# A change to a kernel

A Trainium2 kernel in raw Bass. Each change is traced through the code before it is run; then its result is given, and at the end why.

## The inputs

From the reference program:

~~~python
D_MODEL = 1024
BATCH = 1
SEQ = 256
DEPTH = 1
HEAD_DIM = 64
DSA_HEADS = 16
DSA_KV_DIM = 64
IDX_HEADS = 8
IDX_DIM = 32
DSA_TOPK = 256
NSA_HEADS = 16
NSA_KV_HEADS = 2
NSA_GROUP = NSA_HEADS // NSA_KV_HEADS
CMP_BLOCK = 32
CMP_STRIDE = 16
SEL_BLOCK = 64
SEL_TOPN = 4
WINDOW = 512
SSD_INNER = 2 * D_MODEL
SSD_HEAD_DIM = 64
SSD_HEADS = SSD_INNER // SSD_HEAD_DIM
SSD_GROUPS = 4
SSD_HPG = SSD_HEADS // SSD_GROUPS
SSD_STATE = 128
SSD_CONV_DIM = SSD_INNER + 2 * SSD_GROUPS * SSD_STATE
CONV_WIDTH = 4
SSD_CHUNK = 128
D_FF = 4 * D_MODEL
Q_BLOCK = 128
EPS = 1e-6
NEG = -1e30
IN_SPLITS = (DSA_HEADS * HEAD_DIM, DSA_KV_DIM, DSA_KV_DIM, IDX_HEADS * IDX_DIM, IDX_DIM, IDX_HEADS,
             NSA_HEADS * HEAD_DIM, 6 * NSA_KV_HEADS * HEAD_DIM, 3 * NSA_HEADS,
             SSD_INNER, SSD_CONV_DIM, SSD_HEADS, 3 * D_MODEL)
D_IN = sum(IN_SPLITS)
DEPTH_2 = 2
EPS_RMS = 1e-6
EPS_LN = 1e-5
W_CONV = D_MODEL
CONV_K = 31
W_POOL = D_MODEL
POOL_WINDOWS = (2, 4, 8, 16)
def setup_inputs(seed=0):
    out = dict(first_inputs(seed))
    for name, value in second_inputs(seed + 1).items():
        if name != "x":
            out[name + "_2"] = value
    return out
def setup_inputs(seed=0):
    import zlib
    import numpy as np
    out = dict(_drawn_inputs(seed))
    spreads = {}
    factors = {'dsa_q_norm': 8.0,
     'dsa_k_norm': 8.0,
     'nsa_q_norm': 8.0,
     'nsa_k_norm': 8.0,
     'nsa_cmp_pos': 8.0,
     'ssd_conv_b': 3.809,
     'ssd_d': 6.833,
     'ssd_norm_g': 5.202,
     'norm2_g': 3.207,
     'norm_even_2': 7.798,
     'conv_a_b_2': 61.642,
     'ln_a_g_2': 64.0,
     'ln_a_b_2': 64.0,
     'pool_b_2': 31.372,
     'pool_scale_2': 2.826,
     'norm_odd_2': 39.04,
     'conv_c_b_2': 36.08,
     'b_rg_2': 195.674,
     'b_ig_2': 64.0,
     'final_norm_2': 23.088}
    for name, (base, spread) in spreads.items():
        noise = np.random.default_rng([zlib.crc32(name.encode()), seed]).standard_normal(out[name].shape)
        drawn = base * np.exp(spread * noise) if base else spread * noise
        out[name] = jnp.asarray(drawn.astype(out[name].dtype))
    for name, factor in factors.items():
        out[name] = (out[name] * factor).astype(out[name].dtype)
    return out
~~~

## The kernel

This version passes the check below. Parts that the changes do not touch are left out, as marked.

~~~python
from contextlib import ExitStack
import concourse.bass as bass
from concourse import mybir
F32 = mybir.dt.float32
F32R = mybir.dt.float32r
ALU = mybir.AluOpType
ACT = mybir.ActivationFunctionType
AX = mybir.AxisListType
P = 128
S = 256
NT = S // P
D = 1024
KD = D // P
HD = 64
NEG = -1e30
MARK = -3e38
TOPK = 64
SCALE = HD ** -0.5
N_CMP = 15
SSD_H = 32
FFC = 4 * D // P
LRU_H = 12
CONV_K = 31
WINDOWS = (2, 4, 8, 16)
RING = 5
HIS = 3
AHEAD = 2
TOK = 408
TOK_IW, TOK_NG, TOK_DT, TOK_DV, TOK_VS, TOK_VW = 0, 8, 56, 88, 152, 280
COLUMNS = [("norm1", 8), ("dq_g", 1), ("dk_g", 1), ("nq_g", 1), ("nk_g", 3), ("cmp_pos", 64),
# ... lines 31 to 38 left out
NCOLS = _n
PHASES = [("iq", 2, 8), ("ik", 1, 8), ("dk", 1, 8), ("kc", 1, 8), ("vc", 1, 8), ("ks", 1, 8), ("kw", 1, 8),
# ... lines 41 to 44 left out
ON_VECTOR = {"br_dsa", "br_nsa", "br_ssd", "ff1", "xr"}
TOKENS = {"w_out": 4, "ff2": 16, "even_yb": 4, "even_ya": 4, "odd_out": 6}
TOKEN_TAG = {"w_out": "mix", "ff2": "ff", "even_yb": "yb", "even_ya": "ya", "odd_out": "ly"}
CLOSES = {1: "w_out", 2: "ff2", 3: "even_ya", 4: "odd_out"}
ON_POOL = {"ly": 9, "ya": 6}
TWICE = {"xbc", "sz", "a_gate", "b_gate", "gate", "pool"}
LATE_TAG = {"iq": "h0u", "ik": "h0u", "dk": "h0u", "kc": "h0u", "vc": "h0u", "ks": "h0u", "kw": "h0u", "val_glu": "h2u"}
HEAD = [("job", "iq", 0), ("job", "iq", 1), ("job", "ik", 0), ("job", "dk", 0), ("job", "kc", 0), ("job", "vc", 0),
        ("job", "ks", 0), ("job", "kw", 0)]
LATE = HEAD + [("job", "val_glu", j) for j in range(6)]
GAIN = {"h0u": "norm1", "y": "ssd_g", "h1": "norm2", "h2u": "even_g", "h3u": "odd_g"}
TURNED = {"h1": 1, "h2u": 2, "h3u": 3}
HF_ROUND = {0: 0, 2: 1, 3: 2}
PLAIN = {"b_val", "pool"}
XT, HH, HL, DQ, NQ, SZ, XB, MGA, MGB, XD = 0, 8, 16, 24, 32, 40, 56, 80, 88, 96
KCP, DK, KC, VC, KS, KW = 40, 44, 45, 46, 47, 48
WTOK, HF0 = 56, 69
WCMP = 80
RL, IDX = 96, 100
IQ, IKZ = 112, 114
XW, HST = 112, 116
HF = 116
FFH, FFL, FFR, FFS = 24, 56, 88, 92
UB, VA, TA, AC, GA, GB, BV, DP, YA, YB, YAL, YBL, SQ = 24, 33, 41, 49, 57, 65, 73, 82, 90, 98, 106, 33, 114
XC, U2, WG, H3L, GG, LA, W1, H3H, LYH, LYL = 24, 36, 48, 84, 60, 72, 96, 108, 36, 72
ARENA = 124
def opening(steps):
    out, at = [], 0
# ... lines 73 to 86 left out
    def token_parts(name):
        n = TOKENS[name]
        return [(u, t) for u in range(n) for t in range(NT)]
# ... lines 90 to 188 left out
    at = 0
# ... lines 190 to 312 left out
        if s[1] not in PLAIN:
            splits.setdefault(("units", u) if u < AHEAD else starts[u - AHEAD], []).append(("wsplit", u))
    final = []
    for s in out:
        final += splits.get(s, []) + [s]
    out = final
    assert len(set(out)) == len(out)
    return out
def psum_tenants(steps):
    turns = {"proj": [], "score": [], "turn": [], "pv": [], "mean": []}
    where = {}
    def add(group, key, readers):
        where[key] = (group, len(turns[group]))
        turns[group].append(readers)
    for s in steps:
        k = s[0]
        if k == "job":
            add("proj", s, "D" if s[1] in ON_VECTOR else "AD" if s[1] in TWICE or s[1] == "val_glu" and s[2] % 2 else "A")
        elif k == "tm" and s[3] == 0:
            add("proj", ("out", s[1], s[2], s[4]), "D")
        elif k == "xt" and s[3] == 0:
            for b in (2 * s[2], 2 * s[2] + 1):
                add("turn" if b == 0 else "pv" if b == 1 else "score", ("xT", s[1], b), "A" if s[1] > 1 else "")
        elif k == "bcast":
            add("mean", ("norm", s[1]), "A")
        elif k in ("tok", "cmp_mm", "idx", "st"):
            add("score", s, "A")
        elif k in ("sA", "pA", "cbt"):
            add("score", s, "D")
        elif k == "rgi":
            add("score", s, "AD")
        elif k == "qm":
            if s[1] == 0:
                add("mean", ("qroot",), "A")
        elif k == "uA":
            add("score", s, "A")
        elif k in ("vcmp", "pT", "sB", "btr"):
            add("turn", s, "A")
        elif k == "xtr":
            add("turn", s, "D")
        elif k == "sC" and (s[1] < 16 or s[1] % 2 == 1):
            add("pv", s, "A")
        elif k == "uB":
            add("pv", s, "D")
        elif k in ("norm", "acum", "ynorm"):
            add("mean", s, "A")
        elif k == "qsq":
            add("pv", s, "A")
        elif k == "lns" and s[1] == 0:
            add("mean", ("ln",), "D")
        elif k == "lnv":
            add("mean", s, "A")
    return where, turns
def program(nc, x_t, x_tok, w_stream, w_tok, w_cmp, w_rgi, cols, rows, g_rows, out):
    steps = schedule()
# ... lines 368 to 370 left out
    at, milestone, used, filled_at = 0, 0, {}, {}
# ... lines 372 to 393 left out
    with ExitStack() as ctx:
        def sb(name, shape):
            return ctx.enter_context(nc.sbuf_tensor(name, shape, F32))
        def psum(name, shape):
            return ctx.enter_context(nc.psum_tensor(name, shape, F32))
        sems = {}
        def sem(name):
            if name not in sems:
                sems[name] = ctx.enter_context(nc.semaphore(name))
            return sems[name]
        def under(name, shape, back):
            return nc.alloc_sbuf_tensor_at(name, shape, F32R, offset=nc.sbuf_base - back)
# ... lines 406 to 409 left out
        ring_hi = ctx.enter_context(nc.sbuf_tensor("ring_hi", [P, HIS, 8, P], F32R))
        par = sb("par", [P, NCOLS])
        row = sb("row", [P, 2 * SSD_H])
# ... lines 413 to 427 left out
        rq = sb("rq", [P, 64])
        nrq = sb("nrq", [P, 64])
        pct = arena[:, IQ:IQ + 4, :].rearrange("p (t c) s -> p t (c s)", t=NT)
        bmt = kk_d[:, :, :].rearrange("p a s -> p (a s)").rearrange("p (g n) -> p g n", g=4)
        cbt = kk_s[:, :, :, :].rearrange("p t a s -> p t (a s)")
        caus = sb("caus", [P, NT, S])
        dmask = arena[:, IDX + 2:IDX + 4, :]
# ... lines 435 to 451 left out
        srow = sb("srow", [P, 4, 8])
# ... lines 453 to 456 left out
        bank = {"proj": [psum(f"p_proj{i}", [P, 512]) for i in range(3)],
                "score": [psum(f"p_score{i}", [P, 512]) for i in range(2)],
                "turn": [psum("p_turn", [P, 512])]}
# ... lines 460 to 463 left out
        filled = {g: sem(f"{g}_filled") for g in turns}
        gate_reads = [sum("D" in r for r in turns["proj"][:where[s][1] + 1]) for s in steps
                      if s[0] == "job" and s[1] in ("sz", "a_gate", "b_gate", "gate")]
        read = {(g, e): sem(f"{g}_read_{'act' if e == 'A' else 'dve'}") for g in turns for e in "AD"}
        w_in = [sem(f"w_in{i}") for i in range(RING)]
        def A(c, n=1):
            return arena[:, c, :] if n == 1 else arena[:, c:c + n, :]
        def R(c):
            return arena_r[c // 4][:, c % 4, :]
        def flat(c, n):
            return arena[:, c:c + n, :].rearrange("p c s -> p (c s)")
# ... lines 475 to 483 left out
        def col(name, i=0):
            return par[:, AT[name] + i:AT[name] + i + 1]
        def gate_of(j):
            if j < 16:
                return A((MGA if j < 8 else MGB) + j % 8)
            return [kk_w[:, 0, 0, :], kk_w[:, 0, 1, :], kk_w[:, 1, 0, :], kk_w[:, 1, 1, :],
                    caus[:, 0, :], caus[:, 1, :], sqb[:, 1, :], root[:, 1, :]][j - 16]
        def ln_gate(c):
            return (bank["score"] + bank["turn"] + bank["pv"])[c % 4][:, 0:S]
        def lru_sum(h):
            at = (bank["turn"] + bank["pv"] + bank["score"])[h // 2 % 4]
            return at[:, S * (h % 2):S * (h % 2) + S]
        def slot(key):
            g, n = where[key]
            return bank[g][n % slots[g]][:, 0:256 if g == "mean" else 512]
        def turn(key):
            return where[key][1]
        def x_at(half, t):
            return sbuf_s[:, 2 * t + half, :]
        def turned(q, c):
            return slot(("xT", q, 2 * (c // 4) + c % 2))[:, S * (c // 2 % 2):S * (c // 2 % 2) + S]
        def stat(q, what, n=1, at=0):
            k = 8 * q + {"sum": 0, "mean": 4, "inv": 6}[what] + at
            return small[:, k:k + n]
        def out_at(half, t):
            return flat(HF + 4 * t + 2 * half, 2)
        def readers_done(eng, key):
            g, n = where[key]
            prev = n - slots[g]
            if prev >= 0:
                for e in turns[g][prev]:
                    eng.wait_ge(read[g, e], sum(e in r for r in turns[g][:prev + 1]))
        def was_read(eng, key, reader="A"):
            g, n = where[key]
            eng.wait_ge(read[g, reader], sum(reader in r for r in turns[g][:n + 1]))
# ... lines 519 to 533 left out
        def source_count(tag, c):
            return c + 1 + (8 * HF_ROUND[int(tag[1])] if tag[0] == "h" else 0)
# ... lines 536 to 540 left out
        def on_gpsimd(u):
            if unit_of[u] in ("br_dsa", "dq", "nq", "val_glu", "b_gate", "a_gate", "even_yb", "xr"):
                return True
            if unit_of[u] == "iq":
                return hi_turn[u] == 1
            if unit_of[u] in ("xbc", "gate"):
                return hi_turn[u] % 3 > 0
            return hi_turn[u] % 2 == 0
# ... lines 549 to 552 left out
        def remainder(eng, u):
            eng.wait_ge(sem("w_hi_ready"), hi_turn[u])
            return eng.tensor_tensor(ring_lo[:, u % RING, :, :].rearrange("p k n -> p (k n)"),
                                     ring[:, u % RING, :, :].rearrange("p k n -> p (k n)"),
                                     ring_hi[:, hi_slot[u], :, :].rearrange("p k n -> p (k n)").bitcast(F32),
                                     ALU.subtract)
        def part_remainder(eng, tag, c):
            src, hi, lo, _, _ = parts[tag]
            eng.wait_ge(sem(f"hi_{tag}"), c + 1)
            return eng.tensor_tensor(lo(c), src(c), hi(c).bitcast(F32), ALU.subtract)
        qn = [(A(DK), S, 52), (A(KS), S, 54), (A(KW), S, 55),
              (kcr[:, 0, :, :].rearrange("p g n -> p (g n)"), 64, 53)]
        def soft(i):
            if i < 16:
                return i // 8, i % 8, kk_d[:, :, :], DQ, dmask, TOK_DV, None
            u, kind = (i - 16) // 2, (i - 16) % 2
            t, c = u // 8, u % 8
            g = c // 4
            kk = (kk_w if kind else kk_s)[:, g, :, :]
            return t, c, kk, NQ, caus, (TOK_VW if kind else TOK_VS) + 64 * g, kind + 1
        CONSTS, ZEROS, IKZ_ZEROS = 5 + 4 * 16, 21, 17
        SMALL_ZEROS = 14
# ... lines 575 to 606 left out
            def note(semaphore):
                n = str(semaphore.name)
                counts[n] = counts.get(n, 0) + 1
                last[:] = [semaphore, counts[n]]
            def settle():
                if last:
                    pool.wait_ge(*last)
                    last.clear()
            def link(ins):
                ins.then_inc(sem("pool_chain"), 1)
                note(sem("pool_chain"))
                settle()
            n = [0]
            def const(ins):
                ins.then_inc(consts, 1)
                note(consts)
                n[0] += 1
# ... lines 624 to 717 left out
        def _(act):
            act.dma_start(row[:, :], rows).then_inc(sem("row_in"), 16)
            counts, last = {}, []
            def note(semaphore):
                n = str(semaphore.name)
                counts[n] = counts.get(n, 0) + 1
                last[:] = [semaphore, counts[n]]
            def settle():
                if last:
                    act.wait_ge(*last)
                    last.clear()
            def link(ins):
                ins.then_inc(sem("act_chain"), 1)
                note(sem("act_chain"))
                settle()
            def take(key):
                act.wait_ge(filled[where[key][0]], turn(key) + 1)
                return slot(key)
# ... lines 736 to 738 left out
            for s in steps:
# ... lines 740 to 744 left out
                if k == "norm":
                    ps = take(s)
                    act.activation(root[:, 0, :], ps, ACT.Sqrt, bias=small[:, 0:1]).then_inc(read["mean", "A"], 1); note(read["mean", "A"])
                elif k == "sq":
                    _, q, fh, t = s
                    was_read(act, ("out", CLOSES[q], fh, t), "D")
                    act.activation(sbuf_t[:, t, :], x_at(fh, t), ACT.Square, accum_out=stat(q, "sum", 1, 2 * t + fh))\
                        .then_inc(sem("ss_ready"), 1); note(sem("ss_ready"))
                    if q == 3 and fh == 0 and t == 0:
# ... lines 754 to 766 left out
                elif k == "spread":
                    ps = take(("norm", s[1]))
                    act.activation(rinv[:, :], ps, ACT.Copy).then_inc(read["mean", "A"], 1); note(read["mean", "A"])
                elif k == "fin":
# ... lines 771 to 779 left out
                elif k == "tok":
                    ps = take(s)
                    act.activation(tok[:, s[1], :], ps[:, 0:TOK], ACT.Copy).then_inc(read["score", "A"], 1); note(read["score", "A"])
                elif k == "softplus":
# ... lines 784 to 790 left out
                elif k == "acum":
                    ps = take(s)
                    act.activation(ac[:, :], ps[:, 0:96], ACT.Copy).then_inc(read["mean", "A"], 1); note(read["mean", "A"])
                    act.wait_ge(sem("decarg_ready"), 1)
                    act.activation(dec[:, :], dec[:, :], ACT.Exp).then_inc(sem("dec_ready"), 1); note(sem("dec_ready"))
                elif k == "cmp_mm":
                    ps = take(s)
                    k_cmp, v_cmp = [ps[0:64, 256 * v:256 * v + 2 * N_CMP].rearrange("p (g n) -> p g n", g=2)
                                    for v in range(2)]
# ... lines 800 to 804 left out
                elif k == "qsq":
                    i = s[1]
                    ps = take(s)
                    act.activation(root[:, i % 2, 0:qn[i][1]], ps[:, 0:qn[i][1]], ACT.Sqrt, bias=small[:, 0:1])\
                        .then_inc(read["pv", "A"], 1); note(read["pv", "A"])
                elif k == "idx":
                    i = s[1]
                    kl = P * (i // 4 + 1)
                    ps = take(s).rearrange("p (h k) -> p h k", h=2)[:, :, 0:kl]
                    if i >= 2:
                        act.wait_ge(sem("rl_used"), i - 1)
                    act.activation(arena[:, RL + 2 * (i % 2):RL + 2 * (i % 2) + 2, 0:kl], ps, ACT.Relu)\
                        .then_inc(read["score", "A"], 1); note(read["score", "A"])
                elif k == "vcmp":
                    ps = take(s)
                    for b in range(2):
                        for g in range(2):
                            for h in range(2):
                                r = 32 * (2 * b + h)
                                ins = act.activation(vcl[r:r + N_CMP, 2 * b + g, 64 * h:64 * h + 64],
                                                     ps[32 * g:32 * g + N_CMP, 0:64], ACT.Copy)
                    ins.then_inc(read["turn", "A"], 1); note(read["turn", "A"])
                elif k == "qroot":
                    ps = take(s)
                    act.activation(root[:, 0, 0:64], ps[:, 0:64], ACT.Sqrt, bias=small[:, 0:1])\
                        .then_inc(read["mean", "A"], 1); note(read["mean", "A"])
                elif k == "pA":
                    t = s[1]
                    act.wait_ge(sem("carg_ready"), t + 1)
                    act.activation(ec[:, :, 0:N_CMP], ec[:, :, 0:N_CMP], ACT.Exp, scale=SCALE)\
                        .then_inc(sem("ce_ready"), 1); note(sem("ce_ready"))
                elif k == "pT":
                    act.activation(pct[:, s[1], :], take(s), ACT.Copy).then_inc(read["turn", "A"], 1)
                elif k == "sE":
                    i = s[1]
                    t = soft(i)[0]
                    kl = P * (t + 1)
                    was_read(act, ("sA", i), "D")
                    for h in range(2):
                        p = sbuf_s[:, i % 4, 256 * h:256 * h + kl]
                        ins = act.activation(p, p, ACT.Exp, bias=srow[:, i % 4, 2 + h:3 + h], scale=-1.0,
                                             accum_out=srow[:, i % 4, 4 + h:5 + h])
                    ins.then_inc(sem("e_ready"), 1); note(sem("e_ready"))
                elif k == "sB":
                    i = s[1]
                    t = soft(i)[0]
                    ps = take(s)
                    if i >= 2:
                        act.wait_ge(sem("pv_done"), i - 1)
                    act.activation(sbuf_t[:, i % 2, 0:256 * (t + 1)], ps[:, 0:256 * (t + 1)], ACT.Copy)\
                        .then_inc(read["turn", "A"], 1); note(read["turn", "A"])
                elif k == "sC" and s in where:
                    i = s[1]
                    t, c, _, q, _, _, _ = soft(i)
                    act.wait_ge(sem("pv_done"), i + 1)
                    act.activation(A(q + c)[:, P * t:P * t + P], slot(s)[:, 0:P], ACT.Copy)\
                        .then_inc(read["pv", "A"], 1); note(read["pv", "A"])
                elif k == "xsilu":
                    j = s[1]
                    was_read(act, ("job", "xbc", j), "D")
                    if j >= 1:
                        act.wait_ge(sem("silu_done"), j)
                    act.activation(xth, A(XB + j), ACT.Tanh).then_inc(sem("xtanh"), 1); note(sem("xtanh"))
                elif k == "btr":
                    ps = take(s)
                    act.activation(bmt[:, :, :].rearrange("p g n -> p (g n)"), ps, ACT.Copy)\
                        .then_inc(read["turn", "A"], 1); note(read["turn", "A"])
                elif k == "st":
                    g = s[1]
                    ps = take(s)
                    act.activation(hst[:, 512 * g:512 * g + 512], ps, ACT.Copy).then_inc(read["score", "A"], 1); note(read["score", "A"])
                elif k == "uE":
                    i = s[1]
                    t, hq = i // 8, i % 8
                    ps = take(("uA", i))
                    l = sbuf_s[:, i % 4, :]
                    act.wait_ge(sem("pv_done"), 48 + max(i - 3, 0))
# ... lines 882 to 900 left out
                elif k == "split":
# ... lines 902 to 913 left out
                    elif tag in TURNED:
                        if c < 4:
                            act.wait_ge(sem("xt_done"), TURNED[tag])
                        else:
                            take(("xT", TURNED[tag], 2 + c % 2))
                        if c % 4 >= 2:
                            act.wait_ge(sem(f"lo_{tag}"), c - 1)
# ... lines 921 to 929 left out
                elif k == "ynorm":
                    ps = take(s)
                    act.activation(root[:, 0, :], ps, ACT.Sqrt, bias=small[:, 3:4], scale=0.5).then_inc(read["mean", "A"], 1); note(read["mean", "A"])
                elif k == "lsq":
# ... lines 934 to 936 left out
                elif k == "lnv":
                    ps = take(s)
                    act.activation(root[:, 0, :], ps, ACT.Sqrt, bias=small[:, 1:2]).then_inc(read["mean", "A"], 1); note(read["mean", "A"])
                elif k == "lnout":
# ... lines 941 to 989 left out
                elif k == "rgi":
                    h = s[1]
                    ps = take(s)
                    rg, ig = ps[:, 0:S], ps[:, S:2 * S]
                    act.activation(rg, rg, ACT.Tanh, bias=half[:, 16 + h:17 + h], scale=0.5)
# ... lines 995 to 1001 left out
                elif k == "job" and s[1] not in ON_VECTOR:
# ... lines 1003 to 1006 left out
                        act.wait_ge(filled["proj"], filled_at[s])
                    ps = slot(s)[:, 0:S]
                    done = read["proj", "A"]
                    if name == "pool":
                        act.activation(ps, ps, ACT.Identity, bias=half[:, 56 + j:57 + j],
                                       scale=col("pool_s", j)).then_inc(done, 1); note(done)
                    elif name == "iq":
                        act.activation(A(IQ + j), ps, ACT.Copy).then_inc(done, 1); note(done)
                    elif name == "ik":
                        act.wait_ge(sem("zeros"), IKZ_ZEROS)
                        for a in range(4):
                            ins = act.activation(ikz[32 * a:32 * a + 32, a, :], ps[32 * a:32 * a + 32, :], ACT.Copy)
                        ins.then_inc(done, 1); note(done)
                    elif name in ("dk", "kc", "vc", "ks", "kw"):
                        to = {"dk": DK, "kc": KC, "vc": VC, "ks": KS, "kw": KW}[name]
                        act.activation(A(to), ps, ACT.Copy).then_inc(done, 1); note(done)
                    elif name in ("dq", "nq"):
                        n = j if name == "dq" else 8 + j
                        act.activation(A((DQ if name == "dq" else NQ) + j), ps, ACT.Copy)
                        if n >= 2:
                            act.wait_ge(sem("qm_done"), n - 1)
                        act.activation(sqb[:, n % 2, :], ps, ACT.Square).then_inc(done, 1); note(done)
                    elif name == "xbc":
                        act.activation(A(XB + j), ps, ACT.Identity, scale=half[:, 64 + 4 * j + 3:65 + 4 * j + 3],
                                       bias=col("ssd_cb", j)).then_inc(done, 1); note(done)
                    elif name == "mg":
                        if j >= 16:
                            was_read(act, ("sA", 47), "D")
                        act.activation(gate_of(j), ps, ACT.Tanh, scale=0.5).then_inc(done, 1); note(done)
                    elif name == "val_glu":
                        c = j // 2
                        if j % 2 == 0:
                            act.activation(A(VA + c), ps, ACT.Copy, scale=0.5).then_inc(done, 1); note(done)
                        else:
                            act.activation(ps, ps, ACT.Tanh, scale=0.5).then_inc(done, 1); note(done)
                    elif name == "b_val":
                        if j == 0:
                            act.wait_ge(sem("pads_ready"), 2)
                        act.activation(A(DP + j), ps, ACT.Copy)
                        act.activation(bv[:, j, 16:16 + S], ps, ACT.Copy, scale=1.0 / WINDOWS[j // 2]).then_inc(done, 1); note(done)
                    elif name in ("sz", "a_gate", "b_gate", "gate"):
                        b = ths[0]
                        ths[0] += 1
                        if b >= 3:
                            act.wait_ge(read["proj", "D"], gate_reads[b - 3])
                        act.activation(th[:, b % 3, :], ps, ACT.Tanh, scale=0.5).then_inc(done, 1); note(done)
        @block.vector
        def _(dve):
            counts, last = {}, []
            def note(semaphore):
                n = str(semaphore.name)
                counts[n] = counts.get(n, 0) + 1
                last[:] = [semaphore, counts[n]]
            def settle():
                if last:
                    dve.wait_ge(*last)
                    last.clear()
            def link(ins):
                ins.then_inc(sem("dve_chain"), 1)
                note(sem("dve_chain"))
                settle()
            def pair(ins):
                ins.then_inc(sem("dve_chain"), 1)
                note(sem("dve_chain"))
                dve.wait_ge(sem("dve_chain"), counts[str(sem("dve_chain").name)] - 1)
            def take(key):
                dve.wait_ge(filled[where[key][0]], turn(key) + 1)
                return slot(key)
            zeros = [0]
            def fill(ap, value):
                dve.memset(ap, value).then_inc(sem("zeros"), 1)
                note(sem("zeros"))
                zeros[0] += 1
# ... lines 1080 to 1096 left out
            for s in steps:
# ... lines 1098 to 1273 left out
                elif k == "qap":
# ... lines 1275 to 1277 left out
                    link(dve.reciprocal(rinv[:, 0:w], root[:, i % 2, 0:w]))
                    kk = (kk_d, kk_s, kk_w, kk_c)[i]
                    for half_in in range(2):
                        a = 64 * half_in
                        for half_out in ((half_in,) if i == 0 else (0, 1)):
                            b = 64 * half_out
                            dst = kk[b:b + 64, half_out, :] if i == 0 else kk[b:b + 64, half_in, half_out, :]
                            rows_in, cut = slice(a, a + 64), slice(0, w)
                            if i == 3:
# ... lines 1287 to 1291 left out
                elif k == "idx":
                    i = s[1]
                    t = i // 4
                    kl = P * (t + 1)
                    was_read(dve, s)
                    for h in range(2):
                        head = 2 * (i % 4) + h
                        rl = arena[:, RL + 2 * (i % 2) + h, 0:kl]
                        iw = tok[:, t, TOK_IW + head:TOK_IW + head + 1]
                        acc = A(IDX + t)[:, 0:kl]
                        if head == 0:
                            ins = dve.tensor_scalar(acc, rl, iw, None, ALU.mult)
# ... lines 1304 to 1310 left out
                elif k == "select":
                    t, quarter = s[1:]
                    kl = P * (t + 1)
                    acc = A(IDX + t)[:, 0:kl]
                    if quarter == 0:
                        dve.wait_ge(sem("consts"), CONSTS)
                        link(dve.tensor_tensor(acc, acc, caus[:, t, 0:kl], ALU.add))
                    for _ in range(TOPK // 32):
                        link(dve.max(m8[:, :], acc))
                        link(dve.match_replace(acc, m8[:, :], acc, MARK))
                    if quarter == 3:
                        link(dve.tensor_scalar(acc, acc, MARK, 1.0, ALU.is_equal, ALU.subtract))
                        dve.scalar_tensor_tensor(out=dmask[:, t, 0:kl], in0=acc, scalar=-NEG, in1=caus[:, t, 0:kl],
                                                 op0=ALU.mult, op1=ALU.add)\
                            .then_inc(sem("select_done"), 1); note(sem("select_done"))
                        dve.wait_ge(sem("select_done"), t + 1)
                elif k == "qroot":
                    was_read(dve, ("qroot",))
                    link(dve.reciprocal(rq[:, :], root[:, 0, 0:64]))
                    link(dve.tensor_scalar(nrq[:, :], rq[:, :], -SCALE, None, ALU.mult))
                elif k == "pA":
                    t = s[1]
                    if t == 0:
                        link(dve.memset(pc, 0.0))
                    ps = take(s).rearrange("p (h n) -> p h n", h=16)[:, :, 0:N_CMP]
                    e = ec[:, :, 0:N_CMP]
                    r = rq[:, 32 * t + 16:32 * t + 32]
                    dve.tensor_tensor(e, ps, r.unsqueeze(2).to_broadcast([P, 16, N_CMP]), ALU.mult)\
                        .then_inc(read["score", "D"], 1); note(read["score", "D"])
                    settle()
                    link(dve.tensor_tensor(e, e, cneg[:, t, 0:N_CMP].unsqueeze(1).to_broadcast([P, 16, N_CMP]),
                                           ALU.add))
                    link(dve.tensor_reduce(crow[:, 0, :], e, AX.X, ALU.max))
                    dve.tensor_tensor(e, e, crow[:, 0, :].unsqueeze(2).to_broadcast([P, 16, N_CMP]),
                                      ALU.subtract).then_inc(sem("carg_ready"), 1); note(sem("carg_ready"))
                elif k == "pB":
                    t = s[1]
                    e = ec[:, :, 0:N_CMP]
                    dve.wait_ge(sem("ce_ready"), t + 1)
                    link(dve.tensor_reduce(crow[:, 1, :], e, AX.X, ALU.add))
                    link(dve.reciprocal(crow[:, 2, :], crow[:, 1, :]))
                    link(dve.tensor_tensor(crow[:, 2, :], crow[:, 2, :],
                                           gates[:, t, :].rearrange("p (h j) -> p h j", j=3)[:, :, 0], ALU.mult))
                    link(dve.tensor_tensor(e, e, cvis[:, t, 0:N_CMP].unsqueeze(1).to_broadcast([P, 16, N_CMP]),
                                           ALU.mult))
                    if t == 1:
                        dve.wait_ge(filled["turn"], turn(("pT", 0)) + 1)
                    dve.tensor_tensor(pc[:, :, 0:N_CMP], e, crow[:, 2, :].unsqueeze(2).to_broadcast([P, 16, N_CMP]),
                                      ALU.mult).then_inc(sem("pc_ready"), 1); note(sem("pc_ready"))
                elif k == "sA":
                    i = s[1]
                    t, c, kk, q, mask, v, gate = soft(i)
                    kl = P * (t + 1)
                    ps = take(s).rearrange("p (h k) -> p h k", h=2)[:, :, 0:kl]
                    x = sbuf_s[:, i % 4, :].rearrange("p (h k) -> p h k", h=2)[:, :, 0:kl]
                    if i >= 4:
                        dve.wait_ge(filled["turn"], turn(("sB", i - 4)) + 1)
                    for h in range(2):
                        n = 32 * t + (0 if gate is None else 16) + 2 * c + h
                        ins = dve.tensor_tensor_reduce(out=x[:, h, :], in0=ps[:, h, :], in1=mask[:, t, 0:kl],
                                                       scale=nrq[:, n:n + 1], scalar=-MARK, op0=ALU.add, op1=ALU.min,
                                                       accum_out=srow[:, i % 4, 2 + h:3 + h])
                    ins.then_inc(read["score", "D"], 1); note(read["score", "D"])
                elif k == "sR":
                    i = s[1]
                    t, c, _, _, _, _, gate = soft(i)
                    dve.wait_ge(sem("e_ready"), i + 1)
                    ins = dve.reciprocal(srow[:, i % 4, 6:8], srow[:, i % 4, 4:6])
                    if gate is not None:
                        link(ins)
                        gt = gates[:, t, :].rearrange("p (h j) -> p h j", j=3)[:, 2 * c:2 * c + 2, gate]
                        ins = dve.tensor_tensor(srow[:, i % 4, 6:8], srow[:, i % 4, 6:8], gt, ALU.mult)
                    ins.then_inc(sem("scale_ready"), 1); note(sem("scale_ready"))
                elif k in ("xconv", "oconv"):
                    j = s[1]
                    job = ("job", "xbc" if k == "xconv" else "xr", j)
                    ps = slot(job)
                    dst = A((XB if k == "xconv" else XC) + j)
                    if k == "xconv":
                        was_read(dve, job)
                    else:
                        dve.wait_ge(filled["proj"], filled_at[job])
                        link(dve.tensor_tensor(ps[:, 0:S], ps[:, 0:S], rinv[:, :], ALU.mult))
                        link(dve.tensor_scalar(dst, ps[:, 0:S], col("odd_cw", 4 * j + 3), col("odd_cb", j),
                                               ALU.mult, ALU.add))
                    for tap in range(3):
                        w = half[:, 64 + 4 * j + tap:65 + 4 * j + tap] if k == "xconv" else col("odd_cw", 4 * j + tap)
                        back = 3 - tap
                        ins = dve.scalar_tensor_tensor(out=dst[:, back:S], in0=ps[:, 0:S - back], scalar=w,
                                                       in1=dst[:, back:S], op0=ALU.mult, op1=ALU.add)
# ... lines 1401 to 1408 left out
                elif k == "xtr":
                    i = s[1]
                    t, q = i // 4, i % 4
                    ps = take(s)
                    dve.tensor_tensor(
                        xd[t][:, 512 * q:512 * q + 512].rearrange("p (h e) -> p h e", h=8),
                        ps[:, :].rearrange("p (h e) -> p h e", h=8),
                        sp[:, 5, 32 * t + 8 * q:32 * t + 8 * q + 8].unsqueeze(2).to_broadcast([P, 8, 64]),
                        ALU.mult).then_inc(read["turn", "D"], 1); note(read["turn", "D"])
                elif k == "cbt":
                    ps = take(s).rearrange("p (g i) -> p g i", g=4)
                    dve.tensor_tensor(cbt[:, s[1], :].rearrange("p (g i) -> p g i", g=4), ps,
                                      upper[:, :].unsqueeze(1).to_broadcast([P, 4, P]), ALU.mult)\
                        .then_inc(read["score", "D"], 1); note(read["score", "D"])
# ... lines 1423 to 1451 left out
                elif k == "econv":
# ... lines 1453 to 1459 left out
                    elif eighth == 0:
                        for cc in (c, c + 1):
                            pair(dve.tensor_scalar(sums[:, S * (cc - c):S * (cc - c) + S], ub[:, cc, 0:S],
                                                   col("even_cw", CONV_K * cc), col("even_cb", cc),
                                                   ALU.mult, ALU.add))
                    for tap in range(4 * eighth + (eighth == 0), min(4 * eighth + 4, CONV_K)):
                        if tap == CONV_K - 1:
                            settle()
# ... lines 1468 to 1554 left out
        def _(pe):
            pe.wait_ge(sem("zeros"), SMALL_ZEROS)
            seen = set()
            for s in steps:
# ... lines 1559 to 1592 left out
                elif k == "tm":
# ... lines 1594 to 1596 left out
                    if u == 0:
                        readers_done(pe, key)
                    if t == 0:
                        pe.wait_ge(sem("w_lo_pool" if on_gpsimd(unit) else "w_lo_dve"), lo_turn[unit])
# ... lines 1601 to 1614 left out
                elif k == "tok":
                    t = s[1]
                    readers_done(pe, s)
                    if t == 0:
                        pe.wait_ge(sem("wtok_in"), 16)
# ... lines 1620 to 1624 left out
                elif k == "acum":
                    readers_done(pe, s)
                    pe.wait_ge(sem("consts"), CONSTS)
                    pe.wait_ge(sem("dta_ready"), 2)
                    ps = slot(s)
                    pe.matmul(ps[:, 0:64], upper[:, :], dta[:, :], start=True, stop=True)
                    pe.matmul(ps[:, 64:96], ones[:, :], dta[:, 0:32], start=True, stop=True)\
                        .then_inc(filled["mean"], 1)
                elif k == "cmp_mm":
                    readers_done(pe, s)
                    pe.wait_ge(sem("wcmp_in"), 16)
                    pe.wait_ge(sem("kcp_ready"), 4)
# ... lines 1637 to 1642 left out
                elif k == "qsq":
                    i = s[1]
                    w = qn[i][1]
                    readers_done(pe, s)
                    pe.wait_ge(sem("qsq_ready"), i + 1)
                    pe.matmul(slot(s)[:, 0:w], mean_h[:, :], th[:, i % 2, 0:w], start=True, stop=True)\
                        .then_inc(filled["pv"], 1)
                elif k == "idx":
                    i = s[1]
                    t, m, pair = i // 4, (i % 4) // 2, i % 2
                    kl = P * (t + 1)
                    readers_done(pe, s)
                    was_read(pe, ("job", "ik", 0))
                    ps = slot(s).rearrange("p (h k) -> p h k", h=2)[:, :, 0:kl]
                    pe.matmul(ps, A(IQ + m)[:, P * t:P * t + P], ikz[:, 2 * pair:2 * pair + 2, 0:kl],
                              start=True, stop=True).then_inc(filled["score"], 1)
                elif k == "vcmp":
                    readers_done(pe, s)
                    was_read(pe, ("cmp_mm",))
                    pe.transpose(slot(s)[0:64, 0:64], kcr[0:64, 1, :, :].rearrange("p g n -> p (g n)"),
                                 ident[0:64, 0:64]).then_inc(filled["turn"], 1)
                elif k == "qm":
                    n = s[1]
                    key = ("qroot",)
                    if n == 0:
                        readers_done(pe, key)
                    was_read(pe, ("job", "dq" if n < 8 else "nq", n % 8))
                    for t in range(NT):
                        mm = pe.matmul(slot(key)[:, 32 * t + 2 * n:32 * t + 2 * n + 2],
                                       sqb[:, n % 2, P * t:P * t + P], mean_h[:, 0:P:64], start=True, stop=True)
                    mm.then_inc(sem("qm_done") if n < 15 else filled["mean"], 1)
                elif k == "pA":
                    t = s[1]
                    readers_done(pe, s)
                    pe.wait_ge(sem("kk_ready"), 4)
                    for c in range(8):
                        mm = pe.matmul(slot(s)[:, 64 * c:64 * c + 64], A(NQ + c)[:, P * t:P * t + P],
                                       kk_c[:, c // 4, :, :].rearrange("p h n -> p (h n)"), start=True, stop=True)
                    mm.then_inc(filled["score"], 1)
                elif k == "pT":
                    t = s[1]
                    readers_done(pe, s)
                    pe.wait_ge(sem("pc_ready"), t + 1)
                    for m in range(4):
                        mm = pe.transpose(slot(s)[:, P * m:P * m + P],
                                          pc[:, 4 * m:4 * m + 4, :].rearrange("p h n -> p (h n)"), ident[:, :])
                    mm.then_inc(filled["turn"], 1)
                elif k == "sA":
                    i = s[1]
                    t, c, kk, q, mask, v, gate = soft(i)
                    kl = P * (t + 1)
                    readers_done(pe, s)
                    if i == 0:
                        pe.wait_ge(sem("kk_ready"), 4)
                    if i < 16 and i % 8 == 0:
                        pe.wait_ge(sem("select_done"), t + 1)
                    ps = slot(s).rearrange("p (h k) -> p h k", h=2)[:, :, 0:kl]
                    pe.matmul(ps, A(q + c)[:, P * t:P * t + P], kk[:, :, 0:kl], start=True, stop=True)\
                        .then_inc(filled["score"], 1)
                elif k == "sB":
                    i = s[1]
                    t = soft(i)[0]
                    readers_done(pe, s)
                    pe.wait_ge(sem("p_ready"), i + 1)
                    for kt in range(t + 1):
                        for h in range(2):
                            n = 2 * kt + h
                            mm = pe.transpose(slot(s)[:, P * n:P * n + P],
                                              sbuf_s[:, i % 4, 256 * h + P * kt:256 * h + P * kt + P], ident[:, :])
                    mm.then_inc(filled["turn"], 1)
                elif k == "sC":
                    i = s[1]
                    t, c, _, _, _, v, gate = soft(i)
                    closes = ("sC", i if i < 16 or i % 2 else i + 1)
                    ps = slot(closes)
                    if gate in (None, 1):
                        readers_done(pe, closes)
                    if gate == 1:
                        was_read(pe, ("pT", t))
                        pe.matmul(ps[:, 0:P], vcl[:, 2 * (c % 2) + c // 4, :], pct[:, t, P * (c // 2):P * (c // 2) + P],
                                  start=True, stop=False, skip_group_check=True)
                    was_read(pe, ("sB", i))
                    for h in range(2):
                        for kt in range(t + 1):
                            n = 2 * kt + h
                            mm = pe.matmul(ps[64 * h:64 * h + 64, 0:P], tok[:, kt, v:v + 64],
                                           sbuf_t[:, i % 2, P * n:P * n + P], start=(gate is None and kt == 0),
                                           stop=(kt == t and gate in (None, 2)), skip_group_check=True)
                    mm.then_inc(sem("pv_done"), 1)
                elif k == "xtr":
                    i = s[1]
                    t, q = i // 4, i % 4
                    readers_done(pe, s)
                    if i == 0:
                        pe.wait_ge(sem("silu_done"), 24)
# ... lines 1738 to 1741 left out
                elif k == "btr":
                    readers_done(pe, s)
                    for g in range(4):
                        mm = pe.transpose(slot(s)[:, P * g:P * g + P], A(XB + 16 + g)[:, 0:P], ident[:, :])
                    mm.then_inc(filled["turn"], 1)
                elif k == "cbt":
                    t = s[1]
                    readers_done(pe, s)
                    for g in range(4):
                        mm = pe.matmul(slot(s)[:, P * g:P * g + P], A(XB + 16 + g)[:, P * t:P * t + P],
                                       A(XB + 20 + g)[:, P * t:P * t + P], start=True, stop=True)
                    mm.then_inc(filled["score"], 1)
                elif k == "st":
                    g = s[1]
                    readers_done(pe, s)
                    was_read(pe, ("btr",))
                    pe.wait_ge(sem("xw_ready"), g + 1)
                    pe.matmul(slot(s)[:, :], bmt[:, g, :], xw[:, 512 * (g % 2):512 * (g % 2) + 512], start=True, stop=True)\
                        .then_inc(filled["score"], 1)
                elif k == "uA":
                    i = s[1]
                    t, hq = i // 8, i % 8
                    readers_done(pe, s)
                    for h in range(4):
                        n = 32 * t + 4 * hq + h
                        mm = pe.matmul(slot(s)[:, P * h:P * h + P], dta[:, n:n + 1].to_broadcast([P, P]),
                                       upper[:, :], start=True, stop=True)
                    mm.then_inc(filled["score"], 1)
                elif k == "uB":
                    i = s[1]
                    t, hq = i // 8, i % 8
                    readers_done(pe, s)
                    pe.wait_ge(sem("m_ready"), i + 1)
                    if i == 0:
                        was_read(pe, ("st", 3))
                        was_read(pe, ("xtr", 7), "D")
                    for h in range(4):
                        head = 4 * hq + h
                        o = slot(s)[64 * (h % 2):64 * (h % 2) + 64, P * (h // 2):P * (h // 2) + P]
                        mm = pe.matmul(o, xd[t][:, 64 * head:64 * head + 64], sbuf_s[:, i % 4, P * h:P * h + P],
                                       start=True, stop=(t == 0), skip_group_check=True)
                        if t == 1:
                            mm = pe.matmul(o, hst[:, 64 * head:64 * head + 64], sbuf_t[:, i % 2, P * h:P * h + P],
                                           start=False, stop=True, skip_group_check=True)
                    mm.then_inc(sem("pv_done"), 1)
                elif k == "ysum":
                    c = s[1]
                    key = ("ynorm",)
                    if c == 0:
                        readers_done(pe, key)
                    pe.wait_ge(sem("ysq_ready"), c + 1)
                    pe.matmul(slot(key), mean_d[:, :], th[:, c % 3, :], start=(c == 0), stop=(c == 15),
                              skip_group_check=True).then_inc(filled["mean"] if c == 15 else sem("ysum_done"), 1)
                elif k == "lnm":
                    c = s[1]
# ... lines 1797 to 1861 left out
def kernel(**inputs):
# ... lines 1863 to 1870 left out
    def tiles(m):
        K, N = m.shape
        return m.reshape(K // 128, 128, N // 128, 128).transpose(2, 0, 1, 3)
# ... lines 1874 to 1902 left out
    def chunks(v):
        return v.reshape(-1, 128).T
    def twice(v):
        return np.concatenate([v, v]).reshape(128, 1)
    pos = a["nsa_cmp_pos"][0].reshape(64, 64).T
    columns = {
        "norm1": chunks(a["norm1_g"]), "dq_g": twice(a["dsa_q_norm"][0]), "dk_g": twice(a["dsa_k_norm"][0]),
        "nq_g": twice(a["nsa_q_norm"][0]),
        "nk_g": np.concatenate([twice(a["nsa_k_norm"][0, i]) for i in range(3)], axis=1),
        "cmp_pos": np.concatenate([pos, pos], axis=0),
        "ssd_cw": a["ssd_conv_w"][0].reshape(4, 24, 128).transpose(2, 1, 0).reshape(128, 96),
# ... lines 1914 to 1930 left out
    aps = [nc.dram_tensor(k, v.shape, mybir.dt.from_np(v.dtype), kind="ExternalInput").ap() for k, v in arrays.items()]
    out = nc.dram_tensor("out_t", (128, 2, 1024), F32, kind="ExternalOutput").ap()
# ... lines 1933 to 1937 left out
~~~

## The check

Each version is built for the chip and then run in the instruction-level simulator with its race detector on. The run must end, and the outputs must be finite and agree with the reference within bounds. A version can fail by a data race, a semaphore race, a deadlock, NaN or inf, wrong values, a read of memory that it has not written, or a refusal by the build. The simulator fills memory that was never written with NaN and refuses most reads of bytes that still belong to an earlier tile.

## Change 1, to the kernel above

~~~diff
--- before.py
+++ after.py
@@ -1697,8 +1697,10 @@
                     if i < 16 and i % 8 == 0:
                         pe.wait_ge(sem("select_done"), t + 1)
                     ps = slot(s).rearrange("p (h k) -> p h k", h=2)[:, :, 0:kl]
-                    pe.matmul(ps, A(q + c)[:, P * t:P * t + P], kk[:, :, 0:kl], start=True, stop=True)\
-                        .then_inc(filled["score"], 1)
+                    for h in range(2):
+                        mm = pe.matmul(ps[:, h, :], A(q + c)[64 * h:64 * h + 64, P * t:P * t + P],
+                                       kk[64 * h:64 * h + 64, h, 0:kl], start=True, stop=True)
+                    mm.then_inc(filled["score"], 1)
                 elif k == "sB":
                     i = s[1]
                     t = soft(i)[0]
~~~

### Trace

1. The diff has one hunk, in the PE branch for `sA`. The single matmul from `A(q + c)[:, P*t:P*t+P]` and `kk[:, :, 0:kl]` into `ps`, incrementing `filled["score"]`, becomes two matmuls. Trip h takes stationary partitions 64h to 64h+63, moving `kk[64*h:64*h+64, h, 0:kl]`, and output `ps[:, h, :]`. One increment of `filled["score"]` stays, on the second. Buffers: DQ/NQ arena columns, `kk_d`, `kk_s`, `kk_w` and the two score banks.

2. Are the values the same? For `kk_d`, `qap` forms `dst = kk[b:b + 64, half_out, :]` with `half_out` equal to `half_in`, so only rows 0-63 of plane 0 and rows 64-127 of plane 1 carry keys. For `kk_s` and `kk_w`, `kk[b:b + 64, half_in, half_out, :]` with `b = 64 * half_out` gives the same diagonal within each group. The old product summed each head's 64 rows plus 64 zero rows. The new one drops the zero rows, so arithmetic agrees.

3. Shapes by hand. For i=0, t=0, kl=128: stationary [64,128], moving [64,128], output [128,128] at columns 0-127 and then 256-383. For i=8, t=1, kl=256: outputs are columns 0-255 and 256-511. For i=47: u=15, kind=1, t=1, c=7, g=1, moving `kk_w[64h.., 1, h, 0:256]`. Each output fits one 2 KiB bank, and both operands start on partition 0 or 64, so they match. fp32 operands are unchanged.

4. Does the second `start=True` damage the first half? The Trainium skill's PSUM page says the flag clears written bits over the bank, not data. Head 0 is complete in one matmul and nothing accumulates onto it later, so its data stays. This closes.

5. Are counts and waits preserved? `filled["score"]` still rises by one per step, so `turn(key) + 1` on the vector engine holds. `readers_done`, `kk_ready` at 4 and `select_done` at t+1 all precede both matmuls. The vector read of both halves follows the increment on the second matmul; the TensorE page states that matmuls complete in program order, tiles included. The head 0 read is therefore covered, and no deadlock arises.

6. Are the operand bytes written beforehand? The new reads are subsets of the old reads, under the same waits. No unwritten byte becomes reachable; fewer zero blocks are read.

7. May the two matmuls run together, and what do they touch? With K=64, head 0 starts at partition 0 and head 1 at partition 64, so they occupy different row groups of the array: tiles (0,0) and (64,0). The TensorE page says such matmuls run concurrently, starting about 4 ns apart. Both outputs cover partitions 0-127, all four quadrants, of one bank: `slot(s)` selects `bank["score"][n % 2]` once, and `ps[:, 0, :]` and `ps[:, 1, :]` are column halves of that bank. Disjoint columns do not separate them.

8. Does anything order them? Between the two calls stands neither a wait nor an increment; the only increment follows the loop. The PSUM page says different row tiles may not access one bank at the same time, that software must synchronise them, and that such writes at four or more fp32 columns raise `PSUM_COLLISION`. Here there are 128 or 256 columns, on the very first trip and on every later one up to i=47. Completion in order does not keep the streams apart.

9. Compare neighbours. `sC` writes `ps[64 * h:64 * h + 64, 0:P]`: its two halves use different column tiles and disjoint quadrants with K=128, which is allowed. `pA` and `cbt` put several full-height matmuls in one bank, all of one row tile. `idx` writes one bank with a single K=128 matmul over padded `ikz`. None of these printed patterns has the new hazard.

10. Weighing. Values, counts, shapes and initialisation close. What stays open is the pair of unordered row-tile writes into one score bank, met at i=0. The forecast is a PSUM bank conflict reported as a race. The remaining doubt is whether the detector treats two same-queue matmuls as ordered; if it does, the version would give the right numbers.

Verdict before the run: it fails with a data race (chance of passing: 40 in 100).

### Result

The version failed with a data race.

~~~text
PsumBankConflict: PSUM bank conflict (core 0): PE WRITE(p_score1) and the earlier PE WRITE(p_score1) both use PSUM bank 4, partitions 0-31, and nothing orders them: the earlier instruction is PE instruction #724 and engine PE is only synchronized with PE instructions through #696. PSUM collision: two Tensor Engine matmuls from different row tiles (stationary operands at SBUF partitions 0 and 64, tiling mode 64x128) write the same PSUM bank quadrant (partitions 0-127 and 0-127) without ordering. The PE array runs different row tiles of one tiling mode concurrently; on trn2 this is NRT error 1004 (PSUM_COLLISION) at 4 or more fp32 columns per matmul and silently wrong sums at 1-2 columns.
Prior Instruction I-8307 :  PE Matmult wait:S[select_done]>=1 out=[dt.float32@p_score1_set:[[512, 128], [1, 128]]] in=[dt.float32@kk_d_set:[[512, 64], [1, 128]], dt.float32@arena_set+6144:[[31744, 64], [1, 128]]] start_tensor_calc=True stop_tensor_calc=True tile_size=(64, 128) tile_position=(0, 0) 
Current Instruction I-8308 :  PE Matmult out=[dt.float32@p_score1_set+256:[[512, 128], [1, 128]]] in=[dt.float32@kk_d_set+33024:[[512, 64], [1, 128]], dt.float32@arena_set+2037760:[[31744, 64], [1, 128]]] start_tensor_calc=True stop_tensor_calc=True tile_size=(64, 128) tile_position=(64, 0)  update:S[score_filled]++1
~~~

## Trying a fix

Step 8 found this. The `p_score1` matmuls I-8307 and I-8308, in PSUM bank 4, are the h = 0 and h = 1 calls, `tile_position` (0, 0) and (64, 0), 128 columns each. PE is synchronized only through #696, short of #724. A wait on head 0's completion is missing.

~~~diff
--- before.py
+++ after.py
@@ -1701,4 +1701,7 @@
                         mm = pe.matmul(ps[:, h, :], A(q + c)[64 * h:64 * h + 64, P * t:P * t + P],
                                        kk[64 * h:64 * h + 64, h, 0:kl], start=True, stop=True)
+                        if h == 0:
+                            mm.then_inc(sem("head_done"), 1)
+                            pe.wait_ge(sem("head_done"), i + 1)
                     mm.then_inc(filled["score"], 1)
                 elif k == "sB":
~~~

Head 1 now waits for head 0's completion, so the two row tiles never write one bank together. Only PE raises `head_done`, once per `sA`, and each later increment follows the previous wait. `filled["score"]` keeps its count. The next tenant of the bank still waits through `readers_done`. The risks are one more semaphore against the limit, and the left-out schedule, which likely issues `sA` in rising i. Chance of passing: 92 in 100.

The patched version passed the check.

The pass confirms that a wait on head 0's completion before head 1's matmul removes the report, and that one more semaphore fits; the patched version was not run on a chip. The patch cures the fault and keeps both K=64 matmuls, but gives up the overlap of the two heads within a step. The forecast's rising order of `sA` was a guess at left-out lines; the pass fits it.

## Why change 1 failed

The rule that decides the case is on the Trainium skill's PSUM page: row tiles that differ may not write one bank at the same time, and software must keep them apart. Queue order on TensorE does not do that. Before the change one K=128 matmul, a single row tile, wrote both heads' columns. A chip would be harmed: the page's measured error 1004 covers widths of 128 and 256 columns (this kernel was not run on a chip).

The trace in hindsight. Steps 7 and 8 decided it, and they hold. Step 2 rests partly on left-out lines, since the fills that zero the other halves of the `kk` buffers are not printed; the pass of the patched version, which keeps the same K=64 slices, supports it. The result settles step 10's doubt: the checker does not take queue order between two PE matmuls as ordering across row tiles. No second fault showed.

To carry over. When two matmuls use different row tiles of one tiling mode, as the pieces of a matmul split along its contraction rows can, check that they write different PSUM banks (or quadrants) or are ordered by a wait or an explicit drain; disjoint columns of one bank are not enough.
